# A change to a kernel

A Trainium2 kernel in Tile. Each change is traced through the code before it is run; then its result is given, and at the end why.

## The inputs

From the reference program:

~~~python
D_MODEL = 1024
BATCH = 1
SEQ = 512
DEPTH = 1
GRID_W = 64
CTX_LEN = 256
N_Q_HEADS = 8
N_KV_HEADS = 2
HEAD_DIM = 64
GROUP = N_Q_HEADS // N_KV_HEADS
ATTN_DIM = N_Q_HEADS * HEAD_DIM
KV_DIM = N_KV_HEADS * HEAD_DIM
CONV_DIM = D_MODEL - ATTN_DIM
MIX_DIM = ATTN_DIM + CONV_DIM
CONV_K = 3
OFF_K = ATTN_DIM
OFF_V = OFF_K + KV_DIM
OFF_B = OFF_V + KV_DIM
OFF_C = OFF_B + CONV_DIM
OFF_U = OFF_C + CONV_DIM
MIX_IN_DIM = OFF_U + CONV_DIM
D_FF = 2816
N_MOD = 9
ROPE_THETA = 10000.0
Q_BLOCK = 128
ATTN_SCALE = HEAD_DIM ** -0.5
EPS = 1e-6
D_MIX = D_MODEL
RET_HEADS = 4
RET_WIDTH = D_MIX // 2
RET_DK = RET_WIDTH // RET_HEADS
RET_DV = RET_WIDTH // RET_HEADS
GLA_HEADS = 4
GLA_WIDTH = D_MIX - RET_WIDTH
GLA_DV = GLA_WIDTH // GLA_HEADS
GLA_DK = GLA_DV // 2
GLA_RANK = 16
GLA_GATE_NORM = 16.0
CHUNK = 64
ROPE_BASE = 10000.0
N_KEYS = 128
N_EXPERTS = N_KEYS * N_KEYS
PEER_HEADS = 8
PEER_TOPK = 16
PEER_DQ = 256
PEER_BLOCK = 128
N_MOD_2 = 6
IN_COLS = sum(IN_SIZES)
def setup_inputs(seed=0):
    out = dict(first_inputs(seed))
    for name, value in second_inputs(seed + 1).items():
        if name != "x":
            out[name + "_2"] = value
    return out
def setup_inputs(seed=0):
    import zlib
    import numpy as np
    out = dict(_drawn_inputs(seed))
    spreads = {}
    factors = {'norm_ffn1': 4.836,
     'q_norm': 8.0,
     'k_norm': 8.0,
     'attn_out_norm': 3.888,
     'conv_out_norm': 3.896,
     'norm_ffn2': 5.283,
     'norm1_w_2': 5.11,
     'norm2_w_2': 4.561,
     'gla_gk_bias_f_2': 7.121,
     'gla_gk_bias_b_2': 7.716,
     'norm_f_w_2': 2.837}
    for name, (base, spread) in spreads.items():
        noise = np.random.default_rng([zlib.crc32(name.encode()), seed]).standard_normal(out[name].shape)
        drawn = base * np.exp(spread * noise) if base else spread * noise
        out[name] = __import__('jax').numpy.asarray(drawn.astype(out[name].dtype))
    for name, factor in factors.items():
        out[name] = (out[name] * factor).astype(out[name].dtype)
    return out
~~~

## The kernel

This version passes the check below. Parts that the changes do not touch are left out, as marked.

~~~python
from contextlib import ExitStack
import numpy as np
import concourse.bass as bass
import concourse.tile as tile
from concourse import mybir
F32 = mybir.dt.float32
F16 = mybir.dt.float16
U32 = mybir.dt.uint32
I32 = mybir.dt.int32
AF = mybir.ActivationFunctionType
ALU = mybir.AluOpType
AX = mybir.AxisListType.X
MUL, ADD, SUB = ALU.mult, ALU.add, ALU.subtract
P = 128
D = 1024
KT = 8
T = 512
NT = 4
TC = 256
DFF = 2816
NJ = 22
EPS = 1e-6
NEG = -3.0e38
WS = 64.0
AS = 0.125
US = 4.0
GS = 16.0
GPAT = "DPDP"
# ... lines 29 to 48 left out
    def rope(nf):
        inv = (f(10000.0) ** (-np.arange(nf, dtype=f) / f(nf))).astype(f)
        ang = np.concatenate([row[:, None] * inv, col[:, None] * inv], 1).astype(f)
        return [a.reshape(NT, P, 2 * nf).transpose(1, 0, 2).reshape(P, -1).astype(f) for a in (np.cos(ang), np.sin(ang))]
# ... lines 53 to 62 left out
class Rot:
    def __init__(self, items):
        self.items, self.i = items, 0
    def __call__(self):
        r = self.items[self.i % len(self.items)]
        self.i += 1
        return r
def shp(ap, shape):
    if len(shape) == 1:
        return ap
    names = "abcde"[:len(shape)]
    return ap.rearrange(f"p ({' '.join(names)}) -> p {' '.join(names)}", **dict(zip(names, shape)))
class Buf:
    def __init__(self, ap, off, n):
        self.ap, self.off, self.n = ap, off, n
    def f(self, *shape, at=0):
        n = int(np.prod(shape))
        assert at + n <= self.n
        return shp(self.ap[:, at:at + n], shape)
    def h(self, *shape, at=0):
        n = int(np.prod(shape))
        assert at % 2 == 0 and n % 2 == 0 and at + n <= 2 * self.n
        return shp(self.ap[:, at // 2:(at + n) // 2].bitcast(F16), shape)
    def u(self, *shape, at=0):
        n = int(np.prod(shape))
        return shp(self.ap[:, at:at + n].bitcast(U32), shape)
NARENA = 51900
def build(tc, A, cst, coff, out, stop=None, dbg=None):
# ... lines 91 to 93 left out
    sb = es.enter_context(tc.tile_pool(name="sb", bufs=1))
    psp = es.enter_context(tc.tile_pool(name="psp", bufs=1, space=bass.MemoryType.PSUM))
    drp = es.enter_context(tc.tile_pool(name="drp", bufs=1, space=bass.MemoryType.DRAM))
    es.enter_context(tc.manual_schedule())
    es.enter_context(nc.allow_non_contiguous_dma(reason="strided weight tiles"))
    V, S, G, PE, SP = nc.vector, nc.scalar, nc.gpsimd, nc.tensor, nc.sync
    arena = sb.tile([P, NARENA], F32, name="arena")
    holes = [(0, NARENA)]
    def al(n, top=False):
        n = -(-n // 8) * 8
        for i in (range(len(holes) - 1, -1, -1) if top else range(len(holes))):
            o, m = holes[i]
            if m >= n:
                if top:
                    holes[i] = (o, m - n)
                    b = Buf(arena[:, o + m - n:o + m], o + m - n, n)
                else:
                    holes[i] = (o + n, m - n)
                    b = Buf(arena[:, o:o + n], o, n)
                if holes[i][1] == 0:
                    holes.pop(i)
                return b
        raise MemoryError(f"arena: {n} wanted, {holes}")
    def fr(*bs):
        for b in bs:
            holes.append((b.off, b.n))
        holes.sort()
        i = 0
        while i + 1 < len(holes):
            if holes[i][0] + holes[i][1] == holes[i + 1][0]:
                holes[i] = (holes[i][0], holes[i][1] + holes[i + 1][1])
                holes.pop(i + 1)
            else:
                i += 1
    def room(n):
        return any(m >= n for _, m in holes)
    banks = [psp.tile([P, 512], F32, name=f"bank{i}") for i in range(8)]
    def checkpoint(name, ap):
        if dbg is not None and name in dbg:
            n = ap.shape[1:]
            o = dbg[name][:ap.shape[0], :int(np.prod(n))]
            if len(n) > 1:
                o = shp(o, tuple(n))
            G.dma_start(o, ap)
        if stop == name:
            raise Stop
    def mm(o, l, r, start=True, stop=True):
        PE.matmul(o, l, r, start=start, stop=stop)
    def tr(o, i):
        PE.transpose(o, i, (ident if i.dtype == F32 else ident16)[:i.shape[0], :i.shape[0]])
    def mm3(o, ws, xs, first=True, last=True):
        n = len(ws)
        for k in range(n):
            (wh, wl), (xh, xl) = ws[k], xs[k]
            mm(o, wh, xh, first and k == 0, False)
            mm(o, wh, xl, False, False)
            mm(o, wl, xh, False, last and k == n - 1)
    def act(o, i, f=AF.Copy, **kw):
        S.activation(o, i, f, **kw)
    flip = [0]
    def copy(o, i):
        flip[0] ^= 1
        if flip[0]:
            act(o, i)
        else:
            V.tensor_copy(o, i)
    def stt(o, a, s, b, op0, op1):
        V.scalar_tensor_tensor(o, a, s, b, op0=op0, op1=op1)
    def tt(o, a, b, op, e=None):
        (e or V).tensor_tensor(o, a, b, op=op)
    def tsc(o, a, s, op, s2=None, op2=None, e=None):
        if op2 is None:
            (e or V).tensor_scalar(o, a, s, None, op0=op)
        else:
            (e or V).tensor_scalar(o, a, s, s2, op0=op, op1=op2)
    W4 = {k: v[0] for k, v in A.items() if len(v.shape) == 4}
    W = {k: (v[0] if len(v.shape) == 3 and v.shape[0] == 1 else v) for k, v in A.items()}
    def cdma(o, key, eng=None):
        a, n = coff[key]
        (eng or S).dma_start(o, cst[:, a:a + n])
    NSTG, NRAW, NSPL = 2, 2, 5
    stg_free = [al(2048) for _ in range(NSTG)]
    raw_free = [al(2048) for _ in range(NRAW)]
    spl_free = [al(2048) for _ in range(NSPL)]
    q_load, q_raw, q_split = [], [], []
    staged, ready = {}, {}
    def pump_load():
        while q_load and stg_free:
            key, fn = q_load.pop(0)
            staged[key] = stg_free.pop(0)
            fn(staged[key])
            q_split.append(key)
        while q_raw and raw_free:
            key, fn = q_raw.pop(0)
            staged[key] = raw_free.pop(0)
            fn(staged[key])
    info = {}
    def pump_split(n=99):
        pump_load()
        while q_split and spl_free and n > 0:
            key = q_split.pop(0)
            b, s = staged.pop(key), spl_free.pop(0)
            m, sc_ = info[key]
            hi, lo = s.h(m), s.h(m, at=s.n)
            for c in range(0, m, 1024):
                e = min(c + 1024, m)
                act(hi[:, c:e], b.f(m)[:, c:e], scale=sc_)
                stt(lo[:, c:e], b.f(m)[:, c:e], sc_, hi[:, c:e], MUL, SUB)
            ready[key] = s
            stg_free.append(b)
            pump_load()
            n -= 1
    def need(key):
        while key not in ready:
            before = len(ready)
            pump_split(1)
            assert len(ready) > before, (key, q_split[:3], len(spl_free), len(stg_free), list(staged))
        return ready[key]
    def need_raw(key):
        pump_load()
        return staged[key]
    def done_raw(key):
        raw_free.append(staged.pop(key))
        pump_load()
    def done(key):
        spl_free.append(ready.pop(key))
    def ring(lst, n, size=2048):
        while len(lst) > n:
            fr(lst.pop())
        while len(lst) < n:
            lst.append(al(size))
    def wload(key, w, r0, nk, c0, ncol, raw=False, scale=WS):
        src = w[r0:r0 + nk * P, c0:c0 + ncol].rearrange("(k p) c -> p k c", p=P)
        info[key] = (nk * ncol, scale)
        (q_raw if raw else q_load).append((key, lambda b: SP.dma_start(b.f(nk, ncol), src)))
    def wk(b, nk, ncol, c0, n=P):
        h, l = b.h(nk, ncol), b.h(nk, ncol, at=2048)
        return [(h[:, k, c0:c0 + n], l[:, k, c0:c0 + n]) for k in range(nk)]
    small = lambda n: al(n).f(n)
    ident, ones, iota = small(P), small(P), small(P)
    ident16 = al(64).h(P)
    vec, mods, mods2, sc, eps, mcol = small(256), small(144), small(96), small(32), small(8)[:, 0:1], small(64)
    rst = al(768).f(768)
    tmpb = [al(512) for _ in range(3)]
    tmps = [b.f(512) for b in tmpb]
    tmp = Rot(tmps)
    m3 = mods.rearrange("p (n j) -> p n j", j=2)
    m23 = mods2.rearrange("p (n j) -> p n j", j=2)
    mcv = mcol.rearrange("p (a k) -> p a k", k=8)
# ... lines 243 to 245 left out
    vi, r = {}, [0, 0]
    def vrow(t, name, ap, n):
        S.dma_start(rows[t][r[t]:r[t] + n, :], ap)
        vi[name] = 128 * t + r[t]
        r[t] += n
# ... lines 251 to 261 left out
    b_xt, b_ct = al(4096), al(2048)
    xtok, ctok = b_xt.f(NT, D), b_ct.f(2, D)
    SP.dma_start(xtok, A["x"][0].rearrange("(a p) d -> p a d", p=P))
    SP.dma_start(ctok, A["ctx"][0].rearrange("(a p) d -> p a d", p=P))
    vrow(1, "b_mod", r8b(A["b_mod_2"]), 48)
    vrow(1, "final_norm", r8(A["final_norm"]), 8)
    vrow(1, "norm1", r8b(A["norm1_w_2"]), 8)
# ... lines 269 to 280 left out
    cols = lambda name, n: vec[:, vi[name]:vi[name] + n]
    scv = sc.rearrange("p (k j) -> p k j", j=4)
    act(sc.rearrange("p (k j) -> p j k", j=4), vec[:, 0:32].rearrange("p (j k) -> p j k", j=4), AF.Silu)
    for n in range(8):
        wload(("ada", n), W["w_ada"], 0, KT, 256 * n, 256, raw=True)
    rest = [("ada", n) for n in range(8, 36)] + [("mod", n) for n in range(24)]
    moditems = list(rest)
    def put_mod():
        if rest:
            kind, n = rest.pop(0)
            wload((kind, n), W["w_ada"] if kind == "ada" else W["w_mod_2"], 0, KT, 256 * n, 256, raw=True)
    for ch in range(11):
        for g in range(2):
            wload(("f1", ch, g), W["w_ffn1_in"], 0, KT, DFF * g + 256 * ch, 256)
            put_mod()
    for n in range(8):
        for hh in range(2):
            wload(("f1o", n, hh), W["w_ffn1_out"], 11 * P * hh, 11, P * n, P)
            put_mod()
            put_mod()
    b_x, b_c = al(4096), al(2048)
    xT, cT = b_x.f(KT, T), b_c.f(KT, TC)
    pump_load()
    bk = Rot(banks)
    for k in range(KT):
        b = bk()
        for a in range(NT):
            tr(b[:, P * a:P * a + P], xtok[:, a, P * k:P * k + P])
        copy(xT[:, k, :], b)
    for k in range(0, KT, 2):
        b = bk()
        for kk in range(2):
            for a in range(2):
                tr(b[:, 256 * kk + P * a:256 * kk + P * a + P], ctok[:, a, P * (k + kk):P * (k + kk) + P])
        copy(cT[:, k:k + 2, :], b.rearrange("p (a b) -> p a b", a=2))
    fr(b_xt, b_ct)
    checkpoint("xT", b_x.f(4096))
    def mods_pe(key, dst, bias, pair, b, b2):
        w = need_raw(key).f(KT, 256)
        for k in range(KT):
            mm(b[0:2, 0:256], scv[:, k, 2 * pair:2 * pair + 2], w[:, k, :], k == 0, k == KT - 1)
        done_raw(key)
        t = tmp()
        act(t[0:2, 0:256], b[0:2, 0:256])
        n0 = key[1] * 2
        for q in range(2):
            tr(b2[:, 2 * q:2 * q + 2], t[0:2, P * q:P * q + P])
        V.tensor_tensor(dst[:, n0:n0 + 2, :], b2[:, 0:4].rearrange("p (n j) -> p n j", j=2),
                        vec[:, bias + n0:bias + n0 + 2].unsqueeze(2).to_broadcast([P, 2, 2]), op=ADD)
    for n in range(8):
        mods_pe(("ada", n), m3, vi["b_ada"], 0, banks[n % 4], banks[4 + n % 4])
    checkpoint("mods01", mods[:, 0:32])
    macc = Rot([rst[:, 0:256], rst[:, 256:512], rst[:, 512:768]])
    def mods_dve(key, bank):
        kind, n = key
        ada = kind == "ada"
        both = n < 20 if ada else n < 8
        pair = 0 if ada else 1
        w = need_raw(key).f(KT, 256)
        accs = []
        for j in range(2 if both else 1):
            acc = macc()
            cl = lambda k: scv[:, k, 2 * pair + j:2 * pair + j + 1]
            tsc(acc, w[:, 0, :], cl(0), MUL)
            for k in range(1, KT):
                stt(acc, w[:, k, :], cl(k), acc, MUL, ADD)
            accs.append(acc)
        done_raw(key)
        return (key, accs, bank)
    def mods_fin(item):
        (kind, n), accs, bank = item
        dst, bias = (m3, vi["b_ada"]) if kind == "ada" else (m23, vi["b_mod"])
        na = len(accs)
        for j, acc in enumerate(accs):
            for q in range(2):
                tr(bank[:, 256 * j + P * q:256 * j + P * q + P], acc[:, P * q:P * q + P])
        d = dst[:, 2 * n:2 * n + 2, 0:na]
        V.tensor_reduce(d.rearrange("p n j -> p j n"), bank[:, 0:256 * na].rearrange("p (j n c) -> p j n c", j=na, n=2),
                        axis=AX, op=ADD)
        tt(d, d, vec[:, bias + 2 * n:bias + 2 * n + 2].unsqueeze(2).to_broadcast([P, 2, na]), ADD)
    pend = []
    def mhook(i):
        if pend:
            mods_fin(pend.pop(0))
        if moditems and moditems[0] in staged:
            pend.append(mods_dve(moditems.pop(0), banks[6 + (i & 1)]))
    def sumsq(srcs, bank, N):
        acc = tmps[0][:, :N]
        act(acc, srcs[0], AF.Square)
        for i, s_ in enumerate(srcs[1:]):
            q = tmps[1 + i % 2][:, :N]
            act(q, s_, AF.Square)
            tt(acc, acc, q, ADD)
        mm(bank[:, :N], ones, acc)
    def rstd(bank, N, n, o):
        act(o, bank[:, :N], AF.Sqrt, bias=eps, scale=1.0 / n)
        V.reciprocal(o, o)
    def split(src, hi, lo, add=0.0):
        if isinstance(add, float):
            act(hi, src)
            tt(lo, src, hi, SUB)
        else:
            act(hi, src, AF.Identity, bias=add)
            stt(lo, src, add, hi, ADD, SUB)
    def norm_mod(src, N, bank, r_, g, m, i_sh, i_sc, j, dst, mc):
        sumsq([src[:, k, :] for k in range(KT)], bank, N)
        rstd(bank, N, D, r_)
        stt(mcv[:, mc, :], m[:, 8 * i_sc:8 * i_sc + 8, j], 1.0, cols(g, 8), ADD, MUL)
        for k in range(KT):
            t = tmp()[:, :N]
            stt(t, src[:, k, :], mcv[:, mc, k:k + 1], r_, MUL, MUL)
            split(t, dst[0][:, k, :], dst[1][:, k, :], m[:, 8 * i_sh + k, j:j + 1])
    def hpair(b, n):
        return b.h(KT, n), b.h(KT, n, at=KT * n)
    hk = lambda h, a=None, b=None: [(h[0][:, k, a:b], h[1][:, k, a:b]) for k in range(h[0].shape[1])]
    b_h, b_hc = al(4096), al(2048)
    hx, hc = hpair(b_h, T), hpair(b_hc, TC)
    norm_mod(xT, T, banks[6], rst[:, 0:512], "norm_ffn1", m3, 0, 1, 0, hx, 0)
    norm_mod(cT, TC, banks[7], rst[:, 512:768], "norm_ffn1", m3, 0, 1, 1, hc, 1)
    checkpoint("h1", hx[0])
    checkpoint("h1l", hx[1])
    def ffn(tag, ctx, hook):
        N = 768 if ctx else 512
        acts = [al(N) for _ in range(NJ)]
        sets = Rot([(banks[0], banks[1], banks[2]), (banks[3], banks[4], banks[5])])
        X, C = hk(hx), (hk(hc) if ctx else None)
        for j in range(NJ):
            ch, jj = divmod(j, 2)
            b0, b1, b2 = sets()
            for g, b in ((0, b0), (1, b1)):
                w = wk(need((tag, ch, g)), KT, 256, P * jj)
                mm3(b, w, X)
                if ctx:
                    mm3(b2[:, 256 * g:256 * g + 256], w, C)
                if jj == 1:
                    done((tag, ch, g))
            a = acts[j]
            ah, al_ = a.h(N), a.h(N, at=N)
            t1 = tmp()
            act(t1, b0, AF.Silu, scale=1.0 / WS)
            stt(t1, b1, AS / WS, t1, MUL, MUL)
            split(t1, ah[:, 0:512], al_[:, 0:512])
            if ctx:
                t2 = tmp()[:, 0:256]
                act(t2, b2[:, 0:256], AF.Silu, scale=1.0 / WS)
                stt(t2, b2[:, 256:512], AS / WS, t2, MUL, MUL)
                split(t2, ah[:, 512:768], al_[:, 512:768])
            hook(2 * j)
            pump_split(1)
            hook(2 * j + 1)
            pump_split(1)
        return acts
    def ffn_out(tag, acts, ctx, gx, gc, hook):
        N = 768 if ctx else 512
        sets = Rot([(banks[0], banks[1]), (banks[2], banks[3])])
        A_ = [(a.h(N), a.h(N, at=N)) for a in acts]
        for n in range(KT):
            b0, b1 = sets()
            for hh in range(2):
                w = wk(need((tag, n, hh)), 11, P, 0)
                aa = A_[11 * hh:11 * hh + 11]
                mm3(b0, w, [(h[:, 0:512], l[:, 0:512]) for h, l in aa], hh == 0, hh == 1)
                if ctx:
                    mm3(b1[:, 0:256], w, [(h[:, 512:768], l[:, 512:768]) for h, l in aa], hh == 0, hh == 1)
                done((tag, n, hh))
                hook(2 * n + hh)
                if hh == 0:
                    pump_split(1)
                hook(2 * n + hh)
            stt(xT[:, n, :], b0, gx[:, n:n + 1], xT[:, n, :], MUL, ADD)
            if ctx:
                stt(cT[:, n, :], b1[:, 0:256], gc[:, n:n + 1], cT[:, n, :], MUL, ADD)
            pump_split(1)
        fr(*acts)
    acts = ffn("f1", True, mhook)
    for ch in range(9):
        wload(("mix", ch), W["w_mix_in"], 0, KT, 256 * ch, 256)
    for n in range(4):
        wload(("mixo", n), W["w_mix_out"], 0, KT, 256 * n, 256)
    for ch in range(11):
# ... lines 461 to 463 left out
        for hh in range(2):
            wload(("f2o", n, hh), W["w_ffn2_out"], 11 * P * hh, 11, P * n, P)
    wload(("inc", "lr"), W["w_in_2"], 0, KT, 3584, 32)
    for ch in (2, 3, 4, 5, 9, 10, 11):
        wload(("inc", ch), W["w_in_2"], 0, KT, 256 * ch, 256)
    for ch in (0, 1, 2, 3, 4, 5, 6, 7, "lr", 8, 9, 10, 11, 12, 13):
# ... lines 470 to 477 left out
    HG = 0.5 / (WS * AS)
    tsc(mcv[:, 2:4, :], m3[:, 16:24, :].rearrange("p k j -> p j k"), HG, MUL)
    ffn_out("f1o", acts, True, mcv[:, 2, :], mcv[:, 3, :], mhook)
    while moditems or pend:
        mhook(0)
        mhook(1)
    checkpoint("modsx", m3[:, :, 0])
    checkpoint("mods2", m23[:, :, 0])
# ... lines 486 to 488 left out
    norm_mod(cT, TC, banks[7], rst[:, 512:768], "norm_mix", m3, 3, 4, 1, hc, 1)
    norm_mod(xT, T, banks[6], rst[:, 0:512], "norm_mix", m3, 3, 4, 0, hx, 0)
# ... lines 491 to 496 left out
    IW = 1.0 / WS
    hxk, hck = hk(hx), hk(hc)
    def tokmm(o, h, tt_, w):
        xs = [(a[:, P * tt_:P * tt_ + P], b[:, P * tt_:P * tt_ + P]) for a, b in h]
        mm3(o, xs, w)
    def put_v(st, src):
        vs = src.rearrange("p (g d) -> p g d", g=2)
        act(v2[:, st, :, 1, :], vs, scale=IW)
        stt(v2[:, st, :, 0, :], vs, IW, v2[:, st, :, 1, :], MUL, SUB)
        G.tensor_copy(v2[:, st, :, 2, :], v2[:, st, :, 0, :])
# ... lines 507 to 512 left out
        b, b2 = banks[2 + 2 * (a % 2)], banks[3 + 2 * (a % 2)]
# ... lines 514 to 519 left out
    for ch in range(3):
# ... lines 521 to 528 left out
    bk = Rot([banks[6], banks[7], banks[0], banks[1]])
    for ch in range(3, 9):
# ... lines 531 to 549 left out
    cdma(b_rp.f(128, at=128), "sin1")
# ... lines 551 to 555 left out
    G.tensor_tensor(sq, allqk, allqk, op=MUL)
    V.tensor_reduce(ss, sq, axis=AX, op=ADD)
    act(ss, ss, AF.Sqrt, bias=eps, scale=1.0 / 64)
# ... lines 559 to 581 left out
    for o, n, src in ((0, 2, kct), (2, NT, rof[:, :, 8:10, :])):
# ... lines 583 to 588 left out
    bk = Rot(banks)
# ... lines 590 to 611 left out
        s_ = spair()
# ... lines 613 to 615 left out
        for j, (c0, c1) in enumerate(((0, 512), (512, 768))):
# ... lines 617 to 620 left out
        for j, (c0, c1) in enumerate(((0, 512), (512, 768))):
            act(p[:, c0:c1], s_[j][:, 0:c1 - c0], AF.Exp, bias=n[:, 2:3], accum_out=sums[:, a, h, j:j + 1])
        return p
    def ptrans(h, a, p):
        if a == 0:
            pT[h] = b_pt[h % 2].h(6, 2, T)
        for c in range(2):
            b = ptr()
            for i in range(3):
                tr(b[:, P * i:P * i + P], p[:, P * (3 * c + i):P * (3 * c + i) + P])
            src = b[:, 0:384].rearrange("p (s t) -> p s t", s=3)
            hi = pT[h][:, 3 * c:3 * c + 3, 0, P * a:P * a + P]
            act(hi, src)
            tt(pT[h][:, 3 * c:3 * c + 3, 1, P * a:P * a + P], src, hi, SUB)
    def pv(h):
        g, e = h // 4, h % 2
        b = banks[7]
        for st in range(6):
            lh = v2[:, st, g, 1:3] if e == 0 else v2[:, st, g, 0:2]
            lh = lh.rearrange("p a d -> p (a d)")
            for i in range(2):
                mm(b, lh, pT[h][:, st, i, :], st == 0 and i == 0, st == 5 and i == 1)
        t = tmp()
        m0, x0 = 64 * e, 64 * (1 - e)
        act(t[m0:m0 + 64, :], b[x0:x0 + 64, :])
        tt(oT[m0:m0 + 64, h // 2, :], b[m0:m0 + 64, :], t[m0:m0 + 64, :], ADD)
    prev = None
# ... lines 648 to 653 left out
        prev = (*u, p)
# ... lines 655 to 671 left out
        t, t2 = tmp(), tmp()
# ... lines 673 to 678 left out
    for i, (src, g, bank) in enumerate(((gb, "conv_out", banks[6]), (oT, "attn_out", banks[7]))):
        sumsq([src[:, k, :] for k in range(4)], bank, T)
        rstd(bank, T, 512, rst[:, 0:512])
# ... lines 682 to 687 left out
    tsc(mcv[:, 2, :], m3[:, 40:48, 0], IW, MUL)
    def proj_add(tag, gate, src, hook=lambda n: None):
        bk = Rot(banks[0:4])
        for n in range(4):
            w = need((tag, n))
            for q in range(2):
                b = bk()
                mm3(b, wk(w, KT, 256, P * q), src)
                nn = 2 * n + q
                stt(xT[:, nn, :], b, gate[:, nn:nn + 1], xT[:, nn, :], MUL, ADD)
            done((tag, n))
            pump_split(1)
            hook(n)
# ... lines 701 to 703 left out
    acts = ffn("f2", False, lambda i: None)
    tsc(mcv[:, 2, :], m3[:, 64:72, 0], HG, MUL)
    ffn_out("f2o", acts, False, mcv[:, 2, :], None, lambda i: None)
    checkpoint("x3", b_x.f(4096))
    sumsq([xT[:, k, :] for k in range(KT)], banks[6], T)
    rstd(banks[6], T, D, rst[:, 0:512])
# ... lines 710 to 714 left out
    DK = b_lg.f(8, 8, at=32)
# ... lines 716 to 737 left out
    TM = b_T.f(6 * P)
# ... lines 739 to 743 left out
    GU = b_gu.f(512)
# ... lines 745 to 750 left out
    SR = lambda d, c: bSR[d, c].f(4, P)
    SG = lambda d, c: bSG[d, c].f(2, 256)
    for b in bSG.values():
        G.memset(b.f(512), 0.0)
    def log_decay(h, nt, la, w):
        b_l = al(P)
        L_ = b_l.f(P)
# ... lines 758 to 760 left out
        t1, t2 = tmps[0], tmps[1]
# ... lines 762 to 777 left out
    IN2 = {"rq": (0, 2), "rk": (2, 2), "rv": (4, 2), "rg": (6, 2), "gq": (8, 1), "gk": (9, 1), "gv": (10, 2), "gg": (12, 2)}
    def tokproj(tag, name, h, nt, evac):
        c, n = IN2[name]
        ws = [wk(need((tag, c + i)), KT, 256, 0, 256) for i in range(n)]
        bk = Rot(banks[0:4])
        for a in range(nt):
            b = bk()
            for i in range(n):
                tokmm(b[:, 256 * i:256 * i + 256], h, a, ws[i])
            evac(a, b[:, 0:256 * n])
        for i in range(n):
            done((tag, c + i))
    b_ct, b_c, b_hc = al(2048), al(2048), al(2048)
    ctok, cT, hc = b_ct.f(2, D), b_c.f(KT, TC), hpair(b_hc, TC)
    S.dma_start(ctok, A["ctx_2"][0].rearrange("(a p) d -> p a d", p=P))
    bk = Rot(banks)
    for k in range(0, KT, 2):
        b = bk()
        for kk in range(2):
# ... lines 797 to 802 left out
    RKS = 128.0 ** -0.5
# ... lines 804 to 814 left out
    for d in range(2):
# ... lines 816 to 822 left out
        copy(SR(d, 0 if d == 0 else 3), banks[d].rearrange("p (h v) -> p h v", h=4))
    def diag(d, c, src):
        for a in range(2):
            copy(SG(d, c)[64 * a:64 * a + 64, :, P * a:P * a + P], src[64 * a:64 * a + 64, :, P * a:P * a + P])
# ... lines 827 to 853 left out
    cdma(b_r2.f(256, at=256), "sin2")
    for b_ in (b_rq, b_rk):
        x_ = b_.f(NT, 4, 2, 64)
# ... lines 857 to 867 left out
        x_ = b_.f(NT, 512)
# ... lines 869 to 889 left out
    M = b_M.f(4, P)
    Q = b_Q.f(2, 4, P)
# ... lines 892 to 925 left out
        e, s_ = (t.rearrange("p (h v) -> p h v", h=4) for t in (ef, sf))
        ov = o.rearrange("p (h v) -> p h v", h=4)
        act(s_, ov, AF.Square)
        V.tensor_reduce(st, s_, axis=AX, op=ADD)
        act(st, st, AF.Sqrt, bias=eps, scale=1.0 / P)
# ... lines 931 to 1018 left out
    X = [b.f(2, 2, P) for b in b_X[:2]]
# ... lines 1020 to 1023 left out
        cs = slice(P * c, P * c + P)
# ... lines 1025 to 1060 left out
    b_h = al(4096)
    hx = hpair(b_h, T)
# ... lines 1063 to 1068 left out
        for hh in range(2):
# ... lines 1070 to 1079 left out
    NE, GE = P, 8
    NGR = NE // GE
    ring(spl_free, 2)
    ring(raw_free, 0)
# ... lines 1084 to 1089 left out
    def dn_load():
        e = se[0]
        if e < NE:
            SP.dma_start(b_dn[e % 2].f(D), W["peer_down_2"][P * e:P * e + P, :])
            se[0] += 1
# ... lines 1095 to 1109 left out
    def s_mm():
        e = se[2]
        se[2] += 1
        dt_ = b_DT[e % 2]
        dh, dl = dt_.h(KT, P), dt_.h(KT, P, at=1024)
        b = sbk()
        mm3(b[:, 0:ND], [(dh[:, k], dl[:, k]) for k in range(KT)], Xd)
        sg[e] = al(ND, top=True)
        act(sg[e].f(ND), b[:, 0:ND], AF.Gelu, scale=IW)
    def s_step():
        s_tr()
        s_mm()
    for _ in range(2):
        dn_load()
    NV = NT * 8 * 2 * 16
    b_V, b_I, b_TS, b_PO = al(NV), al(NV), al(NV // 2), al(NV // 2)
    Vt, It = b_V.f(NT, 8, 32), b_I.u(NT, 8, 32)
    TS, PO = b_TS.f(NT, 8, 16), b_PO.u(NT, 8, 16)
# ... lines 1128 to 1131 left out
    def top16(v, i, x):
        V.max(v[:, 0:8], x)
        V.max_index(i[:, 0:8], v[:, 0:8], x)
        V.match_replace(x, v[:, 0:8], x, NEG)
        V.max(v[:, 8:16], x)
        V.max_index(i[:, 8:16], v[:, 8:16], x)
    bgq, cands = [], []
    def bg(n):
        for _ in range(min(n, len(bgq))):
            bgq.pop(0)()
    def second(h, a, cd):
        top16(TS[:, a, h], PO[:, a, h], cd)
    def first(h, a, sv):
        for i in range(2):
            top16(Vt[:, a, h, 16 * i:16 * i + 16], It[:, a, h, 16 * i:16 * i + 16], sv[:, i])
        cd = cr()
        tt(cd.f(16, 16), Vt[:, a, h, 0:16].unsqueeze(2).to_broadcast([P, 16, 16]),
           Vt[:, a, h, 16:32].unsqueeze(1).to_broadcast([P, 16, 16]), ADD, G)
        cands.append((h, a, cd.f(256)))
        if len(cands) > 1:
            second(*cands.pop(0))
# ... lines 1153 to 1165 left out
        for aa in range(2):
# ... lines 1167 to 1230 left out
    gscr = drp.tile([NB, P, P, 32], F32, name="gscr")
# ... lines 1232 to 1235 left out
    def gates_out(b, nb, q):
        Gs = b_Gs[nb % 2].f(P, 32)
        act(Gs[:, :, 4 * q:4 * q + 4], b.rearrange("p (t i) -> p i t", t=4))
        if q == 7:
            SP.dma_start(gscr[nb], Gs)
    def gates(a, hook):
        hkT = b_hkT.f(2, 3, P)[:, a % 2]
        for q in range(32):
# ... lines 1244 to 1262 left out
    def ghook(q):
        if q % 8 == 3 and se[2] < 25:
            s_step()
        if q % 4 == 1:
            pump_split(1)
# ... lines 1268 to 1287 left out
        acc, ac = b_acc.f(D), b_ac.f(P)
        ix = b_ix.ap[:, 0:P].bitcast(I32)
        nr = len(b_row)
        def issue(n):
            if n < 2 * P:
                G.indirect_dma_start(out=b_row[n % nr].f(D), out_offset=None,
                                     in_=W["peer_down_2" if n < P else "peer_up_2"],
                                     in_offset=bass.IndirectOffsetOnAxis(ap=ix[:, n % P:n % P + 1], axis=0))
# ... lines 1296 to 1310 left out
    def step(g, n=1):
        for _ in range(n):
            if next(g, 1):
                return
    b_Gt = [al(4 * ND) for _ in range(2)]
    wt = {}
    def load_gates(gr, hf):
        if gr < NGR:
            SP.dma_start(b_Gt[hf].f(NB, 4, 32),
                         gscr[:, :, GE * gr + 4 * hf:GE * gr + 4 * hf + 4, :].rearrange("b p i t -> p b i t"))
    def w_prep(e):
        if e >= NE:
            return
        gt = b_Gt[e // 4 % 2].f(NB, 4, 32)[:, :, e % 4, :]
        t = tmp()[:, 0:ND]
        stt(t.rearrange("p (b t) -> p b t", t=32), sg[e].f(NB, 32), GS, gt, MUL, MUL)
        wt[e] = (sg[e].h(ND), sg[e].h(ND, at=ND))
        split(t, *wt[e])
        if e % 4 == 3:
            load_gates(e // GE + 1, e // 4 % 2)
# ... lines 1331 to 1365 left out
    for _ in range(2 * P):
# ... lines 1367 to 1394 left out
_INS = ["x", "c", "ctx", "c_ctx", "w_ada", "b_ada", "norm_ffn1", "w_ffn1_in", "w_ffn1_out", "norm_mix", "w_mix_in",
# ... lines 1396 to 1399 left out
def kernel(**inputs):
# ... lines 1401 to 1404 left out
    for name in _INS:
        a = np.ascontiguousarray(inputs[name])
        arrays[f"in_{name}_dram"] = a
        args[name] = nc.dram_tensor(f"in_{name}_dram", a.shape, mybir.dt.from_np(a.dtype), kind="ExternalInput").ap()
    cst, coff = constants()
    arrays["const_dram"] = cst
    cst_ap = nc.dram_tensor("const_dram", cst.shape, F32, kind="ExternalInput").ap()
    out = nc.dram_tensor("out_0_dram", (1, T, D), F32, kind="ExternalOutput").ap()
# ... lines 1413 to 1417 left out
~~~

## The check

Each version is built for the chip and then run in the instruction-level simulator with its race detector on. The run must end, and the outputs must be finite and agree with the reference within bounds. A version can fail by a data race, a semaphore race, a deadlock, NaN or inf, wrong values, a read of memory that it has not written, or a refusal by the build. The simulator fills memory that was never written with NaN and refuses most reads of bytes that still belong to an earlier tile. Tile gives a tile its slot at its first write; tiles of one tag take their slots in the order in which the code first writes them, while other ready work may be reordered; a deadlock over slots is found when the kernel is built.

## Change 1, to the kernel above

~~~diff
--- before.py
+++ after.py
@@ -171,9 +171,9 @@
     def cdma(o, key, eng=None):
         a, n = coff[key]
         (eng or S).dma_start(o, cst[:, a:a + n])
-    NSTG, NRAW, NSPL = 2, 2, 5
+    NSTG, NSPL = 2, 5
     stg_free = [al(2048) for _ in range(NSTG)]
-    raw_free = [al(2048) for _ in range(NRAW)]
+    raw_free = []
     spl_free = [al(2048) for _ in range(NSPL)]
     q_load, q_raw, q_split = [], [], []
     staged, ready = {}, {}
@@ -183,6 +183,7 @@
             staged[key] = stg_free.pop(0)
             fn(staged[key])
             q_split.append(key)
+    def pump_raw():
         while q_raw and raw_free:
             key, fn = q_raw.pop(0)
             staged[key] = raw_free.pop(0)
@@ -210,11 +211,11 @@
             assert len(ready) > before, (key, q_split[:3], len(spl_free), len(stg_free), list(staged))
         return ready[key]
     def need_raw(key):
-        pump_load()
+        pump_raw()
         return staged[key]
     def done_raw(key):
         raw_free.append(staged.pop(key))
-        pump_load()
+        pump_raw()
     def done(key):
         spl_free.append(ready.pop(key))
     def ring(lst, n, size=2048):
@@ -222,10 +223,14 @@
             fr(lst.pop())
         while len(lst) < n:
             lst.append(al(size))
-    def wload(key, w, r0, nk, c0, ncol, raw=False, scale=WS):
+    def wload(key, w, r0, nk, c0, ncol, scale=WS):
         src = w[r0:r0 + nk * P, c0:c0 + ncol].rearrange("(k p) c -> p k c", p=P)
         info[key] = (nk * ncol, scale)
-        (q_raw if raw else q_load).append((key, lambda b: SP.dma_start(b.f(nk, ncol), src)))
+        q_load.append((key, lambda b: SP.dma_start(b.f(nk, ncol), src)))
+    def rload(key, eng):
+        kind, c, h = key
+        src = W["w_ada" if kind == "ada" else "w_mod_2"][512 * h:512 * h + 512, 512 * c:512 * c + 512]
+        q_raw.append((key, lambda b: eng.dma_start(b.f(4, 512), src.rearrange("(k p) c -> p k c", p=P))))
     def wk(b, nk, ncol, c0, n=P):
         h, l = b.h(nk, ncol), b.h(nk, ncol, at=2048)
         return [(h[:, k, c0:c0 + n], l[:, k, c0:c0 + n]) for k in range(nk)]
@@ -261,8 +266,22 @@
     vrow(0, "norm_ffn2", r8b(A["norm_ffn2"]), 8)
     b_xt, b_ct = al(4096), al(2048)
     xtok, ctok = b_xt.f(NT, D), b_ct.f(2, D)
-    SP.dma_start(xtok, A["x"][0].rearrange("(a p) d -> p a d", p=P))
-    SP.dma_start(ctok, A["ctx"][0].rearrange("(a p) d -> p a d", p=P))
+    for hh in range(2):
+        SP.dma_start(xtok[:, 2 * hh:2 * hh + 2], A["x"][0, 256 * hh:256 * hh + 256].rearrange("(a p) d -> p a d", p=P))
+    for ch in range(11):
+        for g in range(2):
+            wload(("f1", ch, g), W["w_ffn1_in"], 0, KT, DFF * g + 256 * ch, 256)
+    for n in range(8):
+        for hh in range(2):
+            wload(("f1o", n, hh), W["w_ffn1_out"], 11 * P * hh, 11, P * n, P)
+    ring(raw_free, 8)
+    for c in (2, 0, 1, 3):
+        if c == 3:
+            pump_load()
+            SP.dma_start(ctok, A["ctx"][0].rearrange("(a p) d -> p a d", p=P))
+        for h in range(2):
+            rload(("ada", c, h), SP)
+        pump_raw()
     vrow(1, "b_mod", r8b(A["b_mod_2"]), 48)
     vrow(1, "final_norm", r8(A["final_norm"]), 8)
     vrow(1, "norm1", r8b(A["norm1_w_2"]), 8)
@@ -281,100 +300,19 @@
     cols = lambda name, n: vec[:, vi[name]:vi[name] + n]
     scv = sc.rearrange("p (k j) -> p k j", j=4)
     act(sc.rearrange("p (k j) -> p j k", j=4), vec[:, 0:32].rearrange("p (j k) -> p j k", j=4), AF.Silu)
-    for n in range(8):
-        wload(("ada", n), W["w_ada"], 0, KT, 256 * n, 256, raw=True)
-    rest = [("ada", n) for n in range(8, 36)] + [("mod", n) for n in range(24)]
-    moditems = list(rest)
-    def put_mod():
-        if rest:
-            kind, n = rest.pop(0)
-            wload((kind, n), W["w_ada"] if kind == "ada" else W["w_mod_2"], 0, KT, 256 * n, 256, raw=True)
-    for ch in range(11):
-        for g in range(2):
-            wload(("f1", ch, g), W["w_ffn1_in"], 0, KT, DFF * g + 256 * ch, 256)
-            put_mod()
-    for n in range(8):
-        for hh in range(2):
-            wload(("f1o", n, hh), W["w_ffn1_out"], 11 * P * hh, 11, P * n, P)
-            put_mod()
-            put_mod()
-    b_x, b_c = al(4096), al(2048)
-    xT, cT = b_x.f(KT, T), b_c.f(KT, TC)
-    pump_load()
-    bk = Rot(banks)
-    for k in range(KT):
-        b = bk()
-        for a in range(NT):
-            tr(b[:, P * a:P * a + P], xtok[:, a, P * k:P * k + P])
-        copy(xT[:, k, :], b)
-    for k in range(0, KT, 2):
-        b = bk()
-        for kk in range(2):
-            for a in range(2):
-                tr(b[:, 256 * kk + P * a:256 * kk + P * a + P], ctok[:, a, P * (k + kk):P * (k + kk) + P])
-        copy(cT[:, k:k + 2, :], b.rearrange("p (a b) -> p a b", a=2))
-    fr(b_xt, b_ct)
-    checkpoint("xT", b_x.f(4096))
-    def mods_pe(key, dst, bias, pair, b, b2):
-        w = need_raw(key).f(KT, 256)
-        for k in range(KT):
-            mm(b[0:2, 0:256], scv[:, k, 2 * pair:2 * pair + 2], w[:, k, :], k == 0, k == KT - 1)
-        done_raw(key)
-        t = tmp()
-        act(t[0:2, 0:256], b[0:2, 0:256])
-        n0 = key[1] * 2
-        for q in range(2):
-            tr(b2[:, 2 * q:2 * q + 2], t[0:2, P * q:P * q + P])
-        V.tensor_tensor(dst[:, n0:n0 + 2, :], b2[:, 0:4].rearrange("p (n j) -> p n j", j=2),
-                        vec[:, bias + n0:bias + n0 + 2].unsqueeze(2).to_broadcast([P, 2, 2]), op=ADD)
-    for n in range(8):
-        mods_pe(("ada", n), m3, vi["b_ada"], 0, banks[n % 4], banks[4 + n % 4])
-    checkpoint("mods01", mods[:, 0:32])
-    macc = Rot([rst[:, 0:256], rst[:, 256:512], rst[:, 512:768]])
-    def mods_dve(key, bank):
-        kind, n = key
-        ada = kind == "ada"
-        both = n < 20 if ada else n < 8
-        pair = 0 if ada else 1
-        w = need_raw(key).f(KT, 256)
-        accs = []
-        for j in range(2 if both else 1):
-            acc = macc()
-            cl = lambda k: scv[:, k, 2 * pair + j:2 * pair + j + 1]
-            tsc(acc, w[:, 0, :], cl(0), MUL)
-            for k in range(1, KT):
-                stt(acc, w[:, k, :], cl(k), acc, MUL, ADD)
-            accs.append(acc)
-        done_raw(key)
-        return (key, accs, bank)
-    def mods_fin(item):
-        (kind, n), accs, bank = item
-        dst, bias = (m3, vi["b_ada"]) if kind == "ada" else (m23, vi["b_mod"])
-        na = len(accs)
-        for j, acc in enumerate(accs):
-            for q in range(2):
-                tr(bank[:, 256 * j + P * q:256 * j + P * q + P], acc[:, P * q:P * q + P])
-        d = dst[:, 2 * n:2 * n + 2, 0:na]
-        V.tensor_reduce(d.rearrange("p n j -> p j n"), bank[:, 0:256 * na].rearrange("p (j n c) -> p j n c", j=na, n=2),
-                        axis=AX, op=ADD)
-        tt(d, d, vec[:, bias + 2 * n:bias + 2 * n + 2].unsqueeze(2).to_broadcast([P, 2, na]), ADD)
-    pend = []
-    def mhook(i):
-        if pend:
-            mods_fin(pend.pop(0))
-        if moditems and moditems[0] in staged:
-            pend.append(mods_dve(moditems.pop(0), banks[6 + (i & 1)]))
-    def sumsq(srcs, bank, N):
-        acc = tmps[0][:, :N]
-        act(acc, srcs[0], AF.Square)
-        for i, s_ in enumerate(srcs[1:]):
-            q = tmps[1 + i % 2][:, :N]
-            act(q, s_, AF.Square)
-            tt(acc, acc, q, ADD)
-        mm(bank[:, :N], ones, acc)
-    def rstd(bank, N, n, o):
-        act(o, bank[:, :N], AF.Sqrt, bias=eps, scale=1.0 / n)
-        V.reciprocal(o, o)
+    XA, XB, XC = slice(0, 256), slice(256, 512), slice(512, 768)
+    def ssq(r_, src, first):
+        if first:
+            act(r_, src, AF.Square)
+        else:
+            t = tmp()[:, :src.shape[-1]]
+            act(t, src, AF.Square)
+            tt(r_, r_, t, ADD)
+    def rstd(r_, n, bank):
+        b = bank[:, :r_.shape[-1]]
+        mm(b, ones, r_)
+        act(r_, b, AF.Sqrt, bias=eps, scale=1.0 / n)
+        V.reciprocal(r_, r_)
     def split(src, hi, lo, add=0.0):
         if isinstance(add, float):
             act(hi, src)
@@ -382,75 +320,197 @@
         else:
             act(hi, src, AF.Identity, bias=add)
             stt(lo, src, add, hi, ADD, SUB)
+    def coef(mc, g, m, i_sc, j):
+        stt(mcv[:, mc, :], m[:, 8 * i_sc:8 * i_sc + 8, j], 1.0, cols(g, 8), ADD, MUL)
+    def modnorm(src, r_, mc, m, i_sh, j, hi, lo):
+        for k in range(KT):
+            t = tmp()[:, :src.shape[-1]]
+            stt(t, src[:, k], mcv[:, mc, k:k + 1], r_, MUL, MUL)
+            split(t, hi[:, k], lo[:, k], m[:, 8 * i_sh + k, j:j + 1])
     def norm_mod(src, N, bank, r_, g, m, i_sh, i_sc, j, dst, mc):
-        sumsq([src[:, k, :] for k in range(KT)], bank, N)
-        rstd(bank, N, D, r_)
-        stt(mcv[:, mc, :], m[:, 8 * i_sc:8 * i_sc + 8, j], 1.0, cols(g, 8), ADD, MUL)
         for k in range(KT):
-            t = tmp()[:, :N]
-            stt(t, src[:, k, :], mcv[:, mc, k:k + 1], r_, MUL, MUL)
-            split(t, dst[0][:, k, :], dst[1][:, k, :], m[:, 8 * i_sh + k, j:j + 1])
+            ssq(r_, src[:, k, :], k == 0)
+        rstd(r_, D, bank)
+        coef(mc, g, m, i_sc, j)
+        modnorm(src, r_, mc, m, i_sh, j, *dst)
     def hpair(b, n):
         return b.h(KT, n), b.h(KT, n, at=KT * n)
-    hk = lambda h, a=None, b=None: [(h[0][:, k, a:b], h[1][:, k, a:b]) for k in range(h[0].shape[1])]
+    hk = lambda h, cs=slice(None): [(h[0][:, k, cs], h[1][:, k, cs]) for k in range(h[0].shape[1])]
+    b_x, b_c = al(4096), al(2048)
+    xT, cT = b_x.f(KT, T), b_c.f(KT, TC)
+    bk = Rot(banks)
+    def to_features(tok, dst):
+        for k in range(0, KT, 2):
+            b = bk()
+            for kk in range(2):
+                for a in range(2):
+                    tr(b[:, 256 * kk + P * a:256 * kk + P * a + P], tok[:, a, P * (k + kk):P * (k + kk) + P])
+            copy(dst[:, k:k + 2], b.rearrange("p (a b) -> p a b", a=2))
+    for hh, cs in ((0, XA), (1, XB)):
+        to_features(xtok[:, 2 * hh:2 * hh + 2], xT[:, :, cs])
+        for k in range(KT):
+            ssq(rst[:, cs], xT[:, k, cs], k == 0)
+    fr(b_xt)
+    checkpoint("xT", b_x.f(4096))
+    items = [("ada", c, h) for c in range(4, 18) for h in range(2)] + [("mod", c, h) for c in range(12) for h in range(2)]
+    b_m1 = al(512)
+    macc = [rst[:, 0:512], b_m1.f(512)]
+    pend = []
+    def mods_of(kind):
+        return (m3, vi["b_ada"]) if kind == "ada" else (m23, vi["b_mod"])
+    def mods_half(key):
+        kind, c, h = key
+        na = 2 if c < (10 if kind == "ada" else 4) else 1
+        w = need_raw(key).f(4, 512)
+        for j in range(na):
+            for k in range(4):
+                cl = scv[:, 4 * h + k, 2 * (kind == "mod") + j:][:, 0:1]
+                if h == 0 and k == 0:
+                    tsc(macc[j], w[:, k], cl, MUL)
+                else:
+                    stt(macc[j], w[:, k], cl, macc[j], MUL, ADD)
+        done_raw(key)
+        if h == 1:
+            pend.append((kind, c, na))
+    def mods_fin(kind, c, na):
+        m, bias = mods_of(kind)
+        d = m[:, 4 * c:4 * c + 4, 0:na]
+        for j in range(na):
+            bank = banks[6 + j]
+            for q in range(4):
+                tr(bank[:, P * q:P * q + P], macc[j][:, P * q:P * q + P])
+            V.tensor_reduce(d[:, :, j], bank.rearrange("p (n c) -> p n c", n=4), axis=AX, op=ADD)
+        tt(d, d, vec[:, bias + 4 * c:bias + 4 * c + 4].unsqueeze(2).to_broadcast([P, 4, na]), ADD)
+    def mhook():
+        if pend:
+            mods_fin(*pend.pop())
+        if items and items[0] in staged:
+            mods_half(items.pop(0))
+    b_m2 = al(1024)
+    macc = [b_m2.f(512), b_m2.f(512, at=512)]
+    for h in range(2):
+        mods_half(("ada", 2, h))
+    for n, c in enumerate((0, 1, 3)):
+        b, b2 = banks[2 * n], banks[2 * n + 1]
+        for k in range(KT):
+            mm(b[0:2], scv[:, k, 0:2], need_raw(("ada", c, k // 4)).f(4, 512)[:, k % 4], k == 0, k == KT - 1)
+        t = tmp()
+        act(t[0:2], b[0:2])
+        for q in range(4):
+            tr(b2[:, 2 * q:2 * q + 2], t[0:2, P * q:P * q + P])
+        tt(m3[:, 4 * c:4 * c + 4, :], b2[:, 0:8].rearrange("p (n j) -> p n j", j=2),
+           vec[:, vi["b_ada"] + 4 * c:vi["b_ada"] + 4 * c + 4].unsqueeze(2).to_broadcast([P, 4, 2]), ADD)
+        if n == 0:
+            mods_fin(*pend.pop())
+            for cs in (XA, XB):
+                rstd(rst[:, cs], D, banks[6])
+            to_features(ctok, cT)
+            for k in range(KT):
+                ssq(rst[:, XC], cT[:, k], k == 0)
+            fr(b_ct)
+            pump_split(2)
+        if n == 1:
+            rstd(rst[:, XC], D, banks[7])
+    fr(b_m2)
+    for c in (0, 1, 3):
+        for h in range(2):
+            done_raw(("ada", c, h))
+    ring(raw_free, 2)
+    for key in items[:36]:
+        rload(key, G)
+    pump_raw()
+    checkpoint("mods01", mods[:, 0:32])
     b_h, b_hc = al(4096), al(2048)
     hx, hc = hpair(b_h, T), hpair(b_hc, TC)
-    norm_mod(xT, T, banks[6], rst[:, 0:512], "norm_ffn1", m3, 0, 1, 0, hx, 0)
-    norm_mod(cT, TC, banks[7], rst[:, 512:768], "norm_ffn1", m3, 0, 1, 1, hc, 1)
+    coef(0, "norm_ffn1", m3, 1, 0)
+    coef(1, "norm_ffn1", m3, 1, 1)
+    for cs in (XA, XB):
+        modnorm(xT[:, :, cs], rst[:, cs], 0, m3, 0, 0, hx[0][:, :, cs], hx[1][:, :, cs])
+    modnorm(cT, rst[:, XC], 1, m3, 0, 1, *hc)
     checkpoint("h1", hx[0])
     checkpoint("h1l", hx[1])
+    macc = [rst[:, 0:512], b_m1.f(512)]
+    def kouter(jobs):
+        for k in range(KT):
+            for o, w, x in jobs:
+                (wh, wl), (xh, xl) = w[k], x[k]
+                mm(o, wh, xh, k == 0, False)
+                mm(o, wh, xl, False, False)
+                mm(o, wl, xh, False, k == KT - 1)
     def ffn(tag, ctx, hook):
         N = 768 if ctx else 512
-        acts = [al(N) for _ in range(NJ)]
+        acts = []
         sets = Rot([(banks[0], banks[1], banks[2]), (banks[3], banks[4], banks[5])])
-        X, C = hk(hx), (hk(hc) if ctx else None)
-        for j in range(NJ):
-            ch, jj = divmod(j, 2)
-            b0, b1, b2 = sets()
-            for g, b in ((0, b0), (1, b1)):
-                w = wk(need((tag, ch, g)), KT, 256, P * jj)
-                mm3(b, w, X)
+        C = hk(hc) if ctx else None
+        for ch in range(11):
+            bs = [sets(), sets()]
+            ws = [[wk(need((tag, ch, g)), KT, 256, P * jj) for g in range(2)] for jj in range(2)]
+            if ch == 0:
+                for cs in (XA, XB):
+                    kouter([(bs[jj][g][:, cs], ws[jj][g], hk(hx, cs)) for jj in range(2) for g in range(2)])
+            for jj in range(2):
+                b0, b1, b2 = bs[jj]
+                for g in range(2):
+                    if ch:
+                        mm3(bs[jj][g], ws[jj][g], hk(hx))
+                    if ctx:
+                        mm3(b2[:, 256 * g:256 * g + 256], ws[jj][g], C)
+                    if jj == 1:
+                        done((tag, ch, g))
+                acts.append(al(N))
+                a = acts[-1]
+                ah, al_ = a.h(N), a.h(N, at=N)
+                t1 = tmp()
+                act(t1, b0, AF.Silu, scale=1.0 / WS)
+                stt(t1, b1, AS / WS, t1, MUL, MUL)
+                split(t1, ah[:, 0:512], al_[:, 0:512])
                 if ctx:
-                    mm3(b2[:, 256 * g:256 * g + 256], w, C)
-                if jj == 1:
-                    done((tag, ch, g))
-            a = acts[j]
-            ah, al_ = a.h(N), a.h(N, at=N)
-            t1 = tmp()
-            act(t1, b0, AF.Silu, scale=1.0 / WS)
-            stt(t1, b1, AS / WS, t1, MUL, MUL)
-            split(t1, ah[:, 0:512], al_[:, 0:512])
-            if ctx:
-                t2 = tmp()[:, 0:256]
-                act(t2, b2[:, 0:256], AF.Silu, scale=1.0 / WS)
-                stt(t2, b2[:, 256:512], AS / WS, t2, MUL, MUL)
-                split(t2, ah[:, 512:768], al_[:, 512:768])
-            hook(2 * j)
-            pump_split(1)
-            hook(2 * j + 1)
-            pump_split(1)
+                    t2 = tmp()[:, 0:256]
+                    act(t2, b2[:, 0:256], AF.Silu, scale=1.0 / WS)
+                    stt(t2, b2[:, 256:512], AS / WS, t2, MUL, MUL)
+                    split(t2, ah[:, 512:768], al_[:, 512:768])
+                pump_split(1)
+                hook()
+                pump_split(1)
         return acts
     def ffn_out(tag, acts, ctx, gx, gc, hook):
         N = 768 if ctx else 512
         sets = Rot([(banks[0], banks[1]), (banks[2], banks[3])])
         A_ = [(a.h(N), a.h(N, at=N)) for a in acts]
-        for n in range(KT):
+        part = lambda hh, cs: [(h[:, cs], l[:, cs]) for h, l in A_[11 * hh:11 * hh + 11]]
+        X_ = slice(0, 512)
+        def evac(n, cs, b):
+            x_, g = (cT[:, n], gc) if cs is XC else (xT[:, n, cs], gx)
+            stt(x_, b, g[:, n:n + 1], x_, MUL, ADD)
+            ssq(rst[:, cs], x_, n == 0)
+        for n in range(KT - 1):
             b0, b1 = sets()
             for hh in range(2):
                 w = wk(need((tag, n, hh)), 11, P, 0)
-                aa = A_[11 * hh:11 * hh + 11]
-                mm3(b0, w, [(h[:, 0:512], l[:, 0:512]) for h, l in aa], hh == 0, hh == 1)
+                mm3(b0, w, part(hh, X_), hh == 0, hh == 1)
                 if ctx:
-                    mm3(b1[:, 0:256], w, [(h[:, 512:768], l[:, 512:768]) for h, l in aa], hh == 0, hh == 1)
+                    mm3(b1[:, 0:256], w, part(hh, XC), hh == 0, hh == 1)
                 done((tag, n, hh))
-                hook(2 * n + hh)
-                if hh == 0:
-                    pump_split(1)
-                hook(2 * n + hh)
-            stt(xT[:, n, :], b0, gx[:, n:n + 1], xT[:, n, :], MUL, ADD)
+                hook()
+                pump_split(1)
+            evac(n, X_, b0)
             if ctx:
-                stt(cT[:, n, :], b1[:, 0:256], gc[:, n:n + 1], cT[:, n, :], MUL, ADD)
+                evac(n, XC, b1[:, 0:256])
             pump_split(1)
+        n = KT - 1
+        ws = [wk(need((tag, n, hh)), 11, P, 0) for hh in range(2)]
+        prev = None
+        for i, cs in enumerate(([XC] if ctx else []) + [XA, XB]):
+            b = banks[4 + i][:, 0:256]
+            for hh in range(2):
+                mm3(b, ws[hh], part(hh, cs), hh == 0, hh == 1)
+                if hh == 0 and prev is not None:
+                    rstd(rst[:, prev], D, banks[7])
+            evac(n, cs, b)
+            prev = cs
+        rstd(rst[:, prev], D, banks[7])
+        for hh in range(2):
+            done((tag, n, hh))
         fr(*acts)
     acts = ffn("f1", True, mhook)
     for ch in range(9):
@@ -477,17 +537,27 @@
         wload(("wq", h), W["peer_w_q_2"], 0, KT, 256 * h, 256)
     HG = 0.5 / (WS * AS)
     tsc(mcv[:, 2:4, :], m3[:, 16:24, :].rearrange("p k j -> p j k"), HG, MUL)
+    if items[0][2]:
+        mods_half(items.pop(0))
+    while pend:
+        mods_fin(*pend.pop())
+    macc = [b_h.f(512), b_h.f(512, at=512)]
     ffn_out("f1o", acts, True, mcv[:, 2, :], mcv[:, 3, :], mhook)
-    while moditems or pend:
-        mhook(0)
-        mhook(1)
+    while len(items) > 16:
+        mhook()
+    ring(raw_free, 0)
+    while pend:
+        mods_fin(*pend.pop())
+    fr(b_m1)
     checkpoint("modsx", m3[:, :, 0])
-    checkpoint("mods2", m23[:, :, 0])
     checkpoint("mods2c", m23[:, 0:16, 1])
     checkpoint("x1", b_x.f(4096))
     checkpoint("c1", b_c.f(2048))
-    norm_mod(cT, TC, banks[7], rst[:, 512:768], "norm_mix", m3, 3, 4, 1, hc, 1)
-    norm_mod(xT, T, banks[6], rst[:, 0:512], "norm_mix", m3, 3, 4, 0, hx, 0)
+    coef(0, "norm_mix", m3, 4, 0)
+    coef(1, "norm_mix", m3, 4, 1)
+    modnorm(cT, rst[:, XC], 1, m3, 3, 1, *hc)
+    for cs in (XA, XB):
+        modnorm(xT[:, :, cs], rst[:, cs], 0, m3, 3, 0, hx[0][:, :, cs], hx[1][:, :, cs])
     b_qk = al(NT * 640 + 256)
     qkt = b_qk.f(NT, 10, 64)
     kct = b_qk.f(2, 2, 64, at=NT * 640)
@@ -677,8 +747,9 @@
     fr(b_cu)
     checkpoint("sc", b_gb.f(2048))
     for i, (src, g, bank) in enumerate(((gb, "conv_out", banks[6]), (oT, "attn_out", banks[7]))):
-        sumsq([src[:, k, :] for k in range(4)], bank, T)
-        rstd(bank, T, 512, rst[:, 0:512])
+        for k in range(4):
+            ssq(rst[:, 0:512], src[:, k], k == 0)
+        rstd(rst[:, 0:512], 512, bank)
         for k in range(4):
             kk = k + 4 * (1 - i)
             t = tmp()
@@ -701,12 +772,21 @@
     proj_add("mixo", mcv[:, 2, :], hxk)
     checkpoint("x2", b_x.f(4096))
     norm_mod(xT, T, banks[6], rst[:, 0:512], "norm_ffn2", m3, 6, 7, 0, hx, 0)
-    acts = ffn("f2", False, lambda i: None)
+    b_m1 = al(512)
+    macc = [b_m1.f(512)]
+    ring(raw_free, 2)
+    for key in items:
+        rload(key, G)
+    pump_raw()
+    acts = ffn("f2", False, mhook)
+    while pend:
+        mods_fin(*pend.pop())
+    ring(raw_free, 0)
+    fr(b_m1)
     tsc(mcv[:, 2, :], m3[:, 64:72, 0], HG, MUL)
-    ffn_out("f2o", acts, False, mcv[:, 2, :], None, lambda i: None)
+    ffn_out("f2o", acts, False, mcv[:, 2, :], None, lambda: None)
     checkpoint("x3", b_x.f(4096))
-    sumsq([xT[:, k, :] for k in range(KT)], banks[6], T)
-    rstd(banks[6], T, D, rst[:, 0:512])
+    checkpoint("mods2", m23[:, :, 0])
     for k in range(KT):
         stt(xT[:, k, :], xT[:, k, :], col("final_norm", k), rst[:, 0:512], MUL, MUL)
     checkpoint("x4", b_x.f(4096))
@@ -1080,7 +1160,6 @@
     NE, GE = P, 8
     NGR = NE // GE
     ring(spl_free, 2)
-    ring(raw_free, 0)
     b_DT = [al(1024) for _ in range(2)]
     b_dn = [al(1024) for _ in range(2)]
     sg, se = {}, [0, 0, 0]
~~~

### Trace

1. Hunks in order.
 - Rings: `raw_free = []`; `pump_raw` split from `pump_load`; new `rload` brings [512 x 512] halves into 2048-word buffers.
 - Start: x loads in two halves, `ring(raw_free, 8)`, ada chunks 2, 0, 1, 3 on SP.
 - Norm helpers: `ssq`, `rstd(r_, n, bank)`, `coef`, `modnorm`, and `hk` taking a slice.
 - Prologue: `to_features`, `items`, `mods_half`, `mods_fin`, `b_m1`, `b_m2`.
 - `ffn`: two column pairs per chunk, `kouter` for chunk 0, acts allocated late.
 - `ffn_out`: sums of squares in `rst`, last n split over banks 4 to 6.
 - After f1: `macc` moves to `b_h`, raw ring emptied, 16 items postponed to f2.
 - conv/attn norms and the final norm use `ssq`; the late `ring(raw_free, 0)` is dropped.

2. Raw ring. `ring(raw_free, 8)` gives r0..r7. The c order (2,0,1,3) with two halves takes all eight. Chunk 2 returns r0 and r1 through `mods_half`; `q_raw` is empty, so nothing reloads. Chunks 0, 1, 3 stay in `staged` until after the matmuls, then return r2..r7. `ring(raw_free, 2)` frees r7 down to r2. Each load is 4*512 = 2048 words, and columns reach 18*512 = 9216 and 12*512 = 6144. Exact.

3. First modulation values. `cl` is `scv[:, 4*h+k, ...]`, matching DRAM rows 512h + 128k. For c=2, h=0, k=0 writes `macc` by `tsc`; the other seven products accumulate. Transposing four 128-column blocks and reducing over the 128 former partitions gives mods columns 8..11 for each j. The PE route writes b[0:2] over 512 columns (one bank), copies to `t[0:2]` and transposes into b2[:, 0:8]. Columns 0..15 are all written before `coef` reads 8..15 and `modnorm` reads 0..7.

4. Does `rst` hold the right norm? Each half of x fills XA or XB by `ssq`, first trip overwriting. `rstd` follows at n=0, and XC's at n=1, after ctok is transposed. Meanwhile `macc` is `b_m2`, so the sums survive. Only after the three `modnorm` calls does `macc = [rst[:, 0:512], b_m1...]` return.

5. Transposes. For hh=1, `xtok[:, 2:4]` goes to xT columns 256..511; bank column 256*kk+128*a matches dst[:, k+kk, 128a...]. All 16 blocks of each half are written.

6. Hook counts. `items` holds 28 + 24 = 52; 36 are queued: 28 ada and mod c=0..3. `ffn` hooks 22 times, consuming ada c=4..14. `items[0][2]` is then 0, so no half is open; one pend remains and is finished before `macc` moves. `ffn_out` hooks 7*2 = 14, total 36. Then `items[0] in staged` is false, `len(items)` is 16 and the while loop does not spin. Both raw buffers are back, so `ring(raw_free, 0)` can pop. The last pend closes before `modnorm` rewrites `b_h`.
 `HG` reads columns 16..23, c=4 and 5: written. norm_mix reads 24..39, c=6..9, both j since c < 10. In f2 the 16 items have c >= 4 of mod, so na=1 and the one-entry `macc` suffices; 22 hooks cover them.

7. PSUM groups in `kouter`. Do four open groups share a bank? `bs` is (0,1,2),(3,4,5); jobs target banks 0, 1, 3, 4, one group each. XA ends at k=7 before XB starts in the same bank. The Trainium skill (PSUM) states that a starting matmul clears bits, not data, so finished XA remains. The two ctx groups in b2 are likewise consecutive. Hook transposes use banks 6 and 7, apart from these.

8. Weight lifetimes. `need` for both g precedes their matmuls; `done` occurs only at jj==1 after the last use of each g. `pump_split` at jj=0 cannot take those slots. In `ffn_out` the last n holds two of five; splits are FIFO, so both become ready.

9. `ffn_out` sums. n=0 overwrites `rst[:, 0:512]` and XC; n=1..6 add; n=7 adds per slice, then `rstd` once each for XC, XA, XB. With banks 4, 5, 6 for partial products and 7 for the norm, no accumulation group is disturbed. For f2, XA and XB both receive `rstd`, then `final_norm` reads 0:512. `macc` in `b_h` does not touch `rst`; hx is dead after `ffn`.

10. Space at f1, in words. Printed base: 4096 + 10240 + 3352 = 17688. b_xt, b_ct, eight raws, b_x and b_c reach 46360. After b_m1 (512) and the frees, the holes are 5632, 12288 and 5540. b_h takes 4096 of the first, leaving 1536; b_hc takes 2048 of the second, leaving 10240. Acts of 768: 2 + 13 + 7 = 22, exactly NJ, with 164 words (656 bytes) over in the last hole.
 Total: 17688+512+4096+6144+6144+16896 = 51480 words, 205920 of 207600 bytes. It fits, if the left-out lines that define `rows` take no more than 164 words of arena; whether `rows` is arena space is in left-out lines.

11. Later space. b_x now lies at 40216..44312, splitting the arena differently. For f2, acts take 11264, raws 4096 and b_m1 512 beside 17688 + 4096 + 4096: 41752, ample. Mix and peer phase totals need left-out lines and cannot be formed.

12. Engines and names. `rload` on G is a plain fp32 copy, legal there. `tt` with a PSUM first input runs on V with its other input in SBUF. `ssq` squares on S and adds on V. Buffers freed and reused are all views of `arena`, so overlaps remain ordered by tracked accesses. Printed callers of `rstd` and `hk` match the new signatures; `norm_mod` keeps its own. The f2 hooks take no argument; `proj_add` keeps `hook(n)` with its own default.

13. G queue order: each raw load waits for reads of the slot emitted earlier in the program, so no wait points forward and no cycle forms.

14. Weighing. No data or ordering fault follows from the printed lines. The riskiest new access is `macc` over `rst` and then `b_h`, closed by the `macc = [b_h.f(512), ...]` line after the pend loop. The remaining doubt is the 164-word margin and later fragmentation, either of which would make the build refuse. The forecast is a pass.

Verdict before the run: it passes the check (chance of passing: 77 in 100).

### Result

The version passed the check.

## Why change 1 passed

A near version read memory that it had not written, or went out of bounds:

~~~text
RuntimeError: Attempt to read data for sbuf tensor arena_65 (id: 6) accessed memory that's uninitialized
~~~

From that version to this one:

~~~diff
--- before.py
+++ after.py
@@ -778,4 +778,5 @@
     for key in items:
         rload(key, G)
+    pump_raw()
     acts = ffn("f2", False, mhook)
     while pend:
~~~

The weakest place is the restart of the raw queue before the second FFN. Only 36 of the 52 `items` are queued before the first FFN. The other 16, the halves of ("mod", 4) to ("mod", 11), are queued by `rload(key, G)`, which only appends to `q_raw`. The change took raw loading out of `pump_load`, so `pump_split` no longer starts it. `mhook` cannot start it either: its test `items[0] in staged` comes before `mods_half`, and in this phase only from there are `need_raw` and `done_raw` called.

The line `pump_raw()` before `acts = ffn("f2", False, mhook)` fills both buffers, and each `done_raw` then loads the next. The first 16 of the 22 hooks take the 16 halves, and the 17th finishes the last entry of `pend`, so the loop over `pend` finds it empty.

In the near version this line is missing. All 22 hooks do nothing, `ring(raw_free, 0)` finds both buffers free, and no assert fires. `m23` columns 16 to 47 for j = 0 stay unwritten. The message reports an uninitialized arena read. Likely it is a later read of those columns; it names neither the instruction nor the columns, and the readers are left out.

The code decides this: a queued load runs only when its pump is called. The earlier kernel had `pump_load` serve both queues and drained with `while moditems or pend:`.

The trace in hindsight. The forecast was right. Step 6 comes closest to the cause: it counts 16 remaining items with one column each and 22 hooks. It takes for granted that they are staged and never cites the `pump_raw()` before the second FFN; step 14 names `macc` as the riskiest access instead. Steps 2 and 13 follow the raw buffers without asking who starts the second batch. The total of 51480 words, 205920 bytes, and the 164 words left in the last hole hold.

Step 10 rested on left-out lines for `rows`, and step 11 left the mix and peer phases open. The pass settles for the build and the simulator that the space suffices. Behaviour on a chip is not run.

To carry over. When a shared pump is split into one per queue, check for each batch queued later that something calls its pump first, above all where the consumer skips items that are not yet staged.
